# A change to a kernel

A Trainium2 kernel in raw Bass. Each change is traced through the code before it is run; then its result is given, and at the end why.

## The inputs

From the reference program:

~~~python
D_MODEL = 1024
BATCH = 1
SEQ = 512
DEPTH = 1
N_Q_HEADS = 16
N_KV_HEADS = 2
HEAD_DIM = 64
Q_PER_KV = N_Q_HEADS // N_KV_HEADS
WINDOW = 128
BLOCK = 128
ROPE_THETA = 500000.0
ROPE_DIM = HEAD_DIM // 4
ATTN_W = N_Q_HEADS * HEAD_DIM
KV_W = N_KV_HEADS * HEAD_DIM
CONV_CH = D_MODEL
CONV_WIDTH = 31
D_FF = 2816
PLE_DIM = 256
EPS = 1e-6
NEG_INF = -1e30
SPLIT_SIZES = (ATTN_W, KV_W, KV_W, 2 * CONV_CH, 2 * D_MODEL)
D_IN = sum(SPLIT_SIZES)
CHUNK = 64
MIX_WIDTH = D_MODEL
POOL_WIDTH = MIX_WIDTH // 2
POOL_WINDOWS = (2, 4, 8, 16)
POOL_GROUPS = len(POOL_WINDOWS)
POOL_GROUP_DIM = POOL_WIDTH // POOL_GROUPS
DN_WIDTH = MIX_WIDTH - POOL_WIDTH
DN_HEADS = 4
DN_HEAD_DIM = DN_WIDTH // DN_HEADS
CONV_K = 4
IN_COLS = POOL_WIDTH + 4 * DN_WIDTH + 2 * DN_HEADS
MEM_LEN = 256
XA_HEADS = 4
XA_HEAD_DIM = D_MODEL // XA_HEADS
D_FF_2 = 4 * D_MODEL
_drawn_inputs = setup_inputs
def setup_inputs(seed=0):
    out = dict(first_inputs(seed))
    for name, value in second_inputs(seed + 1).items():
        if name != "x":
            out[name + "_2"] = value
    return out
def setup_inputs(seed=0):
    import zlib
    import numpy as np
    out = dict(_drawn_inputs(seed))
    spreads = {}
    factors = {'q_norm': 8.0,
     'k_norm': 8.0,
     'sinks': 8.0,
     'dw_b': 4.417,
     'conv_ln_g': 2.899,
     'conv_ln_b': 8.0,
     'ffn2_norm': 2.922,
     'ple_gate_norm': 5.893,
     'a_log_2': 3.201,
     'dt_bias_2': 8.0,
     'dn_out_norm_g_2': 4.824,
     'norm_xattn_g_2': 8.0,
     'mem_norm_g_2': 8.0,
     'norm_mlp_g_2': 7.014}
    for name, (base, spread) in spreads.items():
        noise = np.random.default_rng([zlib.crc32(name.encode()), seed]).standard_normal(out[name].shape)
        drawn = base * np.exp(spread * noise) if base else spread * noise
        out[name] = __import__('jax').numpy.asarray(drawn.astype(out[name].dtype))
    for name, factor in factors.items():
        out[name] = (out[name] * factor).astype(out[name].dtype)
    return out
~~~

## The kernel

This version passes the check below. Parts that the changes do not touch are left out, as marked.

~~~python
import numpy as np
T, D = 512, 1024
EPS = 1e-6
NHEAD, NKV = 16, 2
DFF, DFF2, MEM = 2816, 4096, 256
DNH = 4
NEG = -1e30
def gain_layout():
    out, at = {}, 0
    for name, n in (("ffn1_norm", 8), ("mix_norm", 8), ("q_norm", 1), ("k_norm", 1), ("sinks", 16),
                    ("dw_w", 248), ("dw_b", 8), ("conv_ln_g", 8), ("conv_ln_b", 8), ("ffn2_norm", 8),
                    ("ple_norm", 8), ("ple_gate_norm", 8), ("norm_mix_g_2", 8), ("pool_scale_2", 4),
# ... lines 13 to 51 left out
    for lv in range(5):
# ... lines 53 to 71 left out
    def tick(self, kind, *names, by=1):
        kind = f"{self.tag}_{kind}"
        self.count[kind] = self.count.get(kind, 0) + by
        for name in names:
            assert name not in self.book.new, name
            self.book.new[name] = kind, self.count[kind]
        return self.sem(kind), by
    def wait_ge(self, *name):
        if self.book.known is None:
            return
        kind, value = self.book.known[name]
        if self.met.get(kind, 0) < value:
            self.met[kind] = value
            self.e.wait_ge(self.sem(kind), value)
def build(nc, io, book, plan):
# ... lines 87 to 91 left out
    MUL, ADD, SUB = ALU.mult, ALU.add, ALU.subtract
    GL, GN = gain_layout()
    ctx = ExitStack()
    with ctx:
# ... lines 96 to 112 left out
        RAWS, WS = 3, 3
        Hh, Hl = glob("Hh", [128, 8, T], F32R), glob("Hl", [128, 8, T], F32R)
        LOW = cursor[0]
# ... lines 116 to 122 left out
        scr = [glob(f"scr{i}", [128, T]) for i in range(6)]
        acc = glob("acc", [128, T])
        Rt = glob("Rt", [128, T])
        cg = glob("cg", [128, 261])
# ... lines 127 to 152 left out
        raw2 = [at(f"raw2{i}", PB + 56320 + 4096 * i, [128, 1024]) for i in range(2)]
        hi2 = at("hi2", PB + 64512, [128, 1024], F32R)
# ... lines 155 to 160 stand in the diff
        H2h, H2l = at("H2h", PB + 16384, [128, 8, T], F32R), at("H2l", PB + 32768, [128, 8, T], F32R)
        off = [PB]
# ... lines 163 to 168 left out
        qkv = ph2("qkv", [128, 12, 516])
        zt = ph2("zt", [128, 4, T])
        Xm, LT = at("Xm", LOW, [128, 4, 4, 128]), at("LT", LOW + 8192, [128, 4, 4, 128])
        XA = at("XA", LOW, [128, 16, 64])
        o_Tm = off[0]
        Tm = ph2("Tm", [128, 4, 4, 128])
# ... lines 175 to 177 left out
        aT = ph2("aT", [128, 4, 4, 128])
        rows = ph2("rows", [128, 2, T])
# ... lines 180 to 186 left out
        blk32 = lambda t: t.rearrange("p (m c) -> p m c", c=32)
        SL, TTs, Tms, Xs = (blk32(scr[i][:, :]) for i in range(4))
        LTm, TTm = (t.rearrange("p h b c -> p (h b) c") for t in (LT[:, :, :, :], TT[:, :, :, :]))
        masks32 = lambda lv: c2[:, 128 + 32 * lv:160 + 32 * lv].unsqueeze(1).to_broadcast([128, 16, 32])
# ... lines 191 to 206 left out
        def cols(name, n):
            if name not in small_at:
                small_at[name] = small_next[0]
                small_next[0] += n
                assert small_next[0] <= 512
            return small[:, small_at[name]:small_at[name] + n]
# ... lines 213 to 218 left out
        pieces, ends, held_by, bank_of, starts_at = [], {}, {}, {}, [0]
        ring = list(range(8))
# ... lines 221 to 231 left out
        def ps(key):
            return banks[bank_of[key]]
# ... lines 234 to 246 left out
        def tensor_program(pe):
            e = pe.e
            def take(key, pin=False):
                b = ring.pop(0)
                if not pin:
                    ring.append(b)
                bank_of[key] = b
                if b in held_by:
                    pe.wait_ge("free", held_by[b])
                held_by[b] = key
                return banks[b]
# ... lines 258 to 288 left out
            def begun(key, name, col, xh, xl, xn, pin=False):
# ... lines 290 to 305 left out
            def columns(key, src, into, nb=4, at_=0):
                for b in range(nb):
                    ins = e.matmul(into[:, at_ + b:at_ + b + 1], src[:, 128 * b:128 * b + 128], ones[:, 0:1], start=True, stop=True)
                ins.then_inc(*pe.tick("sums", ("cols", key)))
            def spread(key, c, up, pin=False):
                b = take(("R", key), pin)
                pe.wait_ge(*up)
                for k in range(c.shape[1]):
                    ins = e.matmul(b[:, 128 * k:128 * k + 128], c[:, k:k + 1].to_broadcast([128, 128]), ident, start=True, stop=True)
                ins.then_inc(*pe.tick("spread", ("spread", key)))
            def mean_row(key, *up, src=acc, c=260, n=T, pin=False):
                b = take(("R", key), pin)
                pe.wait_ge("ld", "cg")
                pe.wait_ge(*up)
                e.matmul(b[:, 0:n], cg[:, c:c + 1].to_broadcast([128, 128]), src[:, 0:n], start=True, stop=True).then_inc(*pe.tick("spread", ("spread", key)))
            def norm_row(name):
                mean_row(name, "sum", name, 7)
# ... lines 323 to 429 left out
            def pv(i):
                n, g = groups[i]
                b = take(("pv", i))
                first = 1 if n == 0 else 0
# ... lines 434 to 476 left out
            def conv4(i):
                gemm(("cv", i), "w_in_2", 0, 8, [(512 + 128 * i, 128)], Hh, Hl, "mix2")
            def other(what, i):
                gemm((what, i), "w_in_2", 0, 8, [({"pi": 0, "zg": 2048}[what] + 128 * i, 128)], Hh, Hl, "mix2")
            def qk_rows(*tiles):
                for i in tiles:
                    mean_row(("qk", i), "qk_sq", i, src=scr[3 + i % 3], c=128)
# ... lines 484 to 491 left out
            gemm("ab", "w_in_2", 0, 8, [(2560, 4), (None, 28), (2564, 4), (None, 92)], Hh, Hl, "mix2")
            conv4(0)
            qk_rows(4, 5)
            conv4(1)
            qk_rows(6, 7)
# ... lines 497 to 504 stand in the diff
            pe.wait_ge("drow")
            for b in range(4):
                sl = slice(128 * b, 128 * b + 128)
                e.matmul(bt2[:, 4 * b:4 * b + 4], brow[:, sl], cg[0:4, 0:4], start=True, stop=True)
                e.matmul(bt[:, 4 * b:4 * b + 4], grow[:, sl], cg[32:36, 32:36], start=True, stop=True)
                ins = e.matmul(bt[:, 16 + 4 * b:20 + 4 * b], drow[:, sl], cg[32:36, 32:36], start=True, stop=True)
            ins.then_inc(*pe.tick("sums", ("bt",)))
            other("pi", 2)
# ... lines 513 to 522 stand in the diff
                    sl, sq = slice(128 * blk, 128 * blk + 128), slice(4 + 128 * blk, 132 + 128 * blk)
                    ins = e.matmul(kk[:, sl], qkv[:, 4 + h, sq], qkv[:, 4 + h, sq], start=True, stop=True)
                ins.then_inc(*pe.tick("kk", ("kk", h)))
                pe.wait_ge("qk", h)
                for blk in range(4):
                    sl, sq = slice(128 * blk, 128 * blk + 128), slice(4 + 128 * blk, 132 + 128 * blk)
                    ins = e.matmul(kq[:, sl], qkv[:, 4 + h, sq], qkv[:, h, sq], start=True, stop=True)
                ins.then_inc(*pe.tick("kk", ("kq", h)))
# ... lines 531 to 550 left out
            def left_product(lv):
                pe.wait_ge("SL", 2)
                pe.wait_ge("SL3")
                pe.wait_ge("Tms", lv - 1)
                products32(("ix", lv), SL, Tms)
# ... lines 556 to 562 stand in the diff
                    turned(("vv", h), h, lambda blk: qkv[:, 8 + h, 4 + 128 * blk:132 + 128 * blk])
            def keys_turned(*heads):
                for h in heads:
                    turned(("kt", h), h, lambda blk: qkv[:, 4 + h, 4 + 128 * blk:132 + 128 * blk])
            z0 = zg(0)
# ... lines 568 to 633 left out
                        ins = e.matmul(b[c:c + 32, m, :], XA[64:128, 8 * half + m, c:c + 32], TTm[64:128, 8 * half + m, 64:128], start=True, stop=True)
                ins.then_inc(*pe.tick("inv", ("itt6", half)))
            z3(range(5, 8))
# ... lines 637 to 642 stand in the diff
                pe.wait_ge("TT6", h // 2)
                pe.wait_ge("vb", h)
                for blk in range(4):
                    ins = e.matmul(b[:, 128 * blk:128 * blk + 128], TT[:, h, blk, :], vb[:, h, blk, :], start=True, stop=True)
                ins.then_inc(*pe.tick("uw", ("u", h)))
                pe.wait_ge("kbg", h)
                for blk in range(4):
                    ins = e.matmul(c_[:, 128 * blk:128 * blk + 128], kbg[:, h, blk, :], TT[:, h, blk, :], start=True, stop=True)
                ins.then_inc(*pe.tick("uw", ("w", h)))
            def first_half(j):
# ... lines 653 to 664 stand in the diff
                if c:
                    b = take(("wS", c))
                    pe.wait_ge("wT", 3)
                    pe.wait_ge("St", c)
# ... lines 669 to 675 stand in the diff
                else:
                    pe.wait_ge("u_", 3)
                if c < 3:
                    b = take(("kv", c))
# ... lines 680 to 684 left out
                for h in range(4):
                    oo = o[:, 128 * h:128 * h + 128]
                    pe.wait_ge("qg", h)
                    pe.wait_ge("aT", h)
                    if c:
# ... lines 690 to 704 stand in the diff
                gemm(("xq", j), "w_xq_2", 0, 8, [(128 * j, 128)], Hh, Hl, "xq")
            def k_x(j):
# ... lines 707 to 820 left out
        def sync_program(sp):
# ... lines 822 to 825 left out
            def weights(upto):
                for i in range(before.get("at", 0), min(upto, len(plan))):
                    c, r = plan[i], i % RAWS
                    if i >= RAWS:
                        sp.wait_ge("whi", i - RAWS)
                        if not is_early(i - RAWS):
                            sp.wait_ge("wlo", i - RAWS)
                    n = c["n"]
                    src = io["w"][c["at"]:c["at"] + 128 * n].rearrange("(p f) -> p f", p=128)
                    e.dma_start(raw[r][:, 0:n], src).then_inc(*sp.tick(f"raw{r}", ("raw", i), by=16))
                    if is_early(i):
                        sp.wait_ge("kept", i)
                        sp.wait_ge("piece", i - WS)
                        e.dma_start(wlo[i % WS][:, 0:n].bitcast(F32), early_at(i)).then_inc(*sp.tick(f"lo{i % WS}", ("wlo", i), by=16))
                    before["at"] = i + 1
# ... lines 841 to 844 left out
            def make_early():
                for m, i in enumerate(early_pieces()):
# ... lines 847 to 851 left out
                    src = io["w"][c["at"]:c["at"] + 131072].rearrange("(p f) -> p f", p=128)
                    e.dma_start(raw2[m % 2][:, :], src).then_inc(*sp.tick(f"raw2{m % 2}", ("raw2", m), by=16))
# ... lines 854 to 865 left out
            sp.wait_ge("gemm", last_down("f1"))
            sp.wait_ge("kept", early_pieces()[-1])
            load("mask", P8[:, 0, :], io["mask"])
            weights(ends["cp", 7] + 2)
            sp.wait_ge("lo", "mo", 7)
# ... lines 871 to 876 stand in the diff
            weights(len(plan))
            for half in range(2):
                for j in (2, 4, 6, 0):
                    sp.wait_ge("out", j + 1, half)
                    e.dma_start(out_r[:, half, j:j + 2, :], y[:, half, j:j + 2, :]).then_inc(*sp.tick("out", ("stored", j, half), by=16))
            sp.wait_ge("stored", 0, 1)
        def scalar_program(act):
            e = act.e
            before = {}
            def weights(upto):
                for i in range(before.get("at", 0), min(upto, len(plan))):
                    n = plan[i]["n"]
                    act.wait_ge("raw", i)
                    if i >= WS:
                        act.wait_ge("piece", i - WS)
                    e.copy(whi[i % WS][:, 0:n], raw[i % RAWS][:, 0:n]).then_inc(*act.tick("whi", ("whi", i)))
                    before["at"] = i + 1
            def after(key):
                weights(ends[key] + 2)
# ... lines 896 to 912 left out
            def deviation(key, n, scale, *frees):
                act.wait_ge("cols", key)
                e.activation(cols(("sd", key), n), ps(("cols", frees[0] if frees else key))[:, 0:n], AF.Sqrt, bias=epsc, scale=scale).then_inc(
                    *act.tick("sd", ("sd", key), ("free", ("cols", frees[0] if frees else key))))
            def root_row(key, scale=1.0):
                b = ps(("R", key))[:, :]
                act.wait_ge("spread", key)
                e.activation(b, b, AF.Ln, bias=epsc, scale=scale).then_inc(*act.tick("sd", ("ln", key)))
                act.wait_ge("ln", key)
                e.activation(b, b, AF.Exp, scale=-0.5).then_inc(*act.tick("R", ("R", key)))
            def norm_row(name, prev, n=T):
                b = ps(("R", name))[:, 0:n]
                act.wait_ge("spread", name)
                e.activation(b, b, AF.Ln, bias=epsc, scale=1.0).then_inc(*act.tick("sd", ("ln", name)))
                act.wait_ge("ln", name)
                if prev:
                    act.wait_ge("R_done", prev)
                e.activation(Rt[:, 0:n], b, AF.Exp, scale=-0.5).then_inc(*act.tick("R", ("R", name), ("free", ("R", name))))
# ... lines 931 to 934 left out
                e.copy(Rt[:, 0:n], ps(("R", name))[:, 0:n]).then_inc(*act.tick("R", ("R", name), ("free", ("R", name))))
# ... lines 936 to 980 left out
                norm_tile("mix", "mix_norm", j, x[:, j, :], Hh)
# ... lines 982 to 1032 left out
            def soft(i):
# ... lines 1034 to 1041 left out
                for u in range(2):
                    for par in range(2):
                        h = 2 * u + par
                        b = ps(("sc", i, par))
                        ins = e.activation(P4[:, h, lo:256], b[:, 256 * u + lo:256 * u + 256], AF.Exp, bias=nm[:, h:h + 1],
                                           scale=fac[:, h:h + 1], accum_out=sm[:, h:h + 1])
# ... lines 1048 to 1124 left out
            for j in range(8):
# ... lines 1126 to 1130 left out
                if j == 0:
                    act.wait_ge("gemm", ("gb", 7))
                    act.wait_ge("spread", "ln_r")
# ... lines 1134 to 1145 stand in the diff
                    root_row("e")
                glu(tag, f)
            def to_gate(j):
                if j == 0:
                    act.wait_ge("gemm", ("f2", "d", 1, 7))
                    act.wait_ge("spread", "e")
# ... lines 1152 to 1168 left out
                norm_tile("mix2", "norm_mix_g_2", j, x[:, j, :], Hh)
# ... lines 1170 to 1183 left out
            def conv4(i):
                s = scr[i % 3][:, :] if i < 8 else vb[:, i - 8, :, :].rearrange("p b c -> p (b c)")
                act.wait_ge("cv_c", i)
                e.activation(qkv[:, i, 4:516], s, AF.Silu).then_inc(*act.tick("silu", ("cv", i)))
# ... lines 1188 to 1194 left out
            def qk_log(*tiles):
                for i in tiles:
                    act.wait_ge("spread", ("qk", i))
                    if i == 0:
                        act.wait_ge("qkv0")
                    e.activation(long(i), ps(("R", ("qk", i)))[:, :], AF.Ln, bias=epsc, scale=1.0).then_inc(
                        *act.tick("sd", ("ln", ("qk", i)), ("free", ("R", ("qk", i)))))
# ... lines 1202 to 1219 left out
            brow, grow, drow = rows[0:4, 0, :], rows[32:36, 0, :], rows[32:36, 1, :]
# ... lines 1221 to 1228 left out
            e.activation(a2, a2, AF.Exp, scale=-1.0).then_inc(*act.tick("ab", ("ab2",)))
            e.activation(ea[:, 0:1], alog, AF.Exp).then_inc(*act.tick("ab", ("ea",)))
            act.wait_ge("ab2")
            e.activation(a2, a2, AF.Ln, bias=1.0).then_inc(*act.tick("ab", ("ab3",)))
# ... lines 1233 to 1240 left out
            for i in (1, 2):
                conv4(i)
                qk_square(i)
            after(("pi", 0))
            conv4(3)
# ... lines 1246 to 1271 stand in the diff
            chunk(0)
            after(("cv", 8))
            chunk(1)
            after(("cv", 9))
# ... lines 1276 to 1278 left out
            for i in (8, 9, 10):
                conv4(i)
            for g in range(4):
                act.wait_ge("qg", 3)
# ... lines 1283 to 1291 stand in the diff
            e.copy(Xs[32:64, :, :], blk32(ps(("ix5",))[32:64, :])).then_inc(*act.tick("Xm", ("X5", 0)))
            after(("zg", 2))
# ... lines 1294 to 1296 left out
            e.activation(XA[32:64, :, 0:32], blk32(ps(("y5",))[32:64, :]), AF.Copy, scale=-1.0).then_inc(*act.tick("Xm", ("TA5",)))
            act.wait_ge("ix6", 0)
            e.copy(XA[64:128, 0:8, :], ps(("ix6", 0))[64:128, :].rearrange("p (m c) -> p m c", c=64)).then_inc(*act.tick("Xm", ("X6", 0), ("free", ("ix6", 0))))
            act.wait_ge("itt6", 0)
            e.activation(TTm[0:64, 0:8, 64:128], ps(("itt6", 0))[0:64, :].rearrange("p (m c) -> p m c", c=64), AF.Copy, scale=-1.0).then_inc(
# ... lines 1302 to 1305 left out
            def pool_out(g):
                act.wait_ge("gemm", ("po", g))
                act.wait_ge("pl", 3)
                e.activation(scr[po[g]][:, :], ps(("po", g))[:, :], AF.Copy, scale=gcol("pool_scale_2", g)).then_inc(
# ... lines 1310 to 1316 left out
            for h in range(4):
                act.wait_ge("u", h)
                e.copy(flat(u_, h), ps(("u", h))[:, :]).then_inc(*act.tick("u", ("u_", h), ("free", ("u", h))))
            for g in range(4):
                pool_high(g)
            weights(ends["w2", 0, "first"] + 1)
# ... lines 1323 to 1332 stand in the diff
                e.copy(Ydh[:, :, 128 * c:128 * c + 128], scr[4 + c % 2][:, :].rearrange("p (h c) -> p h c", h=4)).then_inc(*act.tick("hi", ("ydh", c), *names))
            for c in range(4):
                if c >= 2:
                    after(("w2", c - 2, "first"))
# ... lines 1337 to 1345 left out
            for j in range(8):
                after(("w2", j))
                act.wait_ge("x", "w2", j)
# ... lines 1349 to 1357 left out
            def soft_x(h):
# ... lines 1359 to 1362 left out
                for n in range(4):
                    ins = e.activation(P[h % 2][:, n, :], ps(("xs", h, n // 2))[:, 256 * (n % 2):256 * (n % 2) + 256], AF.Exp,
                                       bias=nm[:, n:n + 1], scale=cols("r16", 4)[:, n:n + 1], accum_out=sm[:, n:n + 1])
# ... lines 1366 to 1377 left out
            def v_x(half):
                act.wait_ge("gemm", ("xv", half))
                act.wait_ge("r", "mem")
                for a in range(2):
                    e.activation(vm[:, a, 512 * half:512 * half + 512], ps(("xv", half, a))[:, :], AF.Copy,
                                 scale=cols(("r", "mem"), 2)[:, a:a + 1]).then_inc(
# ... lines 1384 to 1464 left out
                e.copy(Rt[:, 256 * half:256 * half + 256], ps(("R", ("pool", half)))[:, 0:256]).then_inc(*act.tick("R", ("R", ("pool", half))))
# ... lines 1466 to 1472 left out
        def vector_program(dve):
            e = dve.e
            before = {}
            def weights(upto):
                for i in range(before.get("at", 0), min(upto, len(plan))):
                    n = plan[i]["n"]
                    h, src = whi[i % WS][:, 0:n], raw[i % RAWS][:, 0:n]
                    if not is_early(i):
                        dve.wait_ge("raw", i)
                        dve.wait_ge("whi", i)
                        if i >= WS:
                            dve.wait_ge("piece", i - WS)
                        e.tensor_tensor(wlo[i % WS][:, 0:n], src, h.bitcast(F32), SUB).then_inc(*dve.tick("wlo", ("wlo", i)))
                    before["at"] = i + 1
# ... lines 1487 to 1494 left out
            def after(key):
                weights(ends[key] + 2)
# ... lines 1497 to 1499 left out
            def add_square(name, j, n=T):
                dve.wait_ge("sq", name, j)
                if j > 1:
                    dve.wait_ge("sum", name, j - 1)
                e.tensor_tensor(acc[:, 0:n], acc[:, 0:n], scr[3 + j % 2][:, 0:n], ADD).then_inc(*dve.tick("sum", ("sum", name, j)))
# ... lines 1505 to 1512 left out
            def reciprocal(key, n):
                dve.wait_ge("sd", key)
                e.reciprocal(cols(("r", key), n), cols(("sd", key), n)).then_inc(*dve.tick("r", ("r", key)))
                return cols(("r", key), n)
# ... lines 1517 to 1566 left out
                        norm_tile("mix", "mix_norm", j, x[:, j, :], Hh, Hl)
# ... lines 1568 to 1570 left out
            def conv(n):
                for j, k in taps[taps_done[0]:taps_done[0] + n]:
                    a = cacc[j % 2][:, :]
                    src, wk = upad[:, j, 2 + k:2 + k + T], gcol("dw_w", 31 * j + k)
# ... lines 1575 to 1656 left out
                    e.tensor_tensor(kd[:, :], kr[:, :], ps(("R", "k"))[:, :], MUL).then_inc(*dve.tick("head", ("kd",), ("free", ("R", "k"))))
# ... lines 1658 to 1727 left out
            mu_bank = lambda: ps(("R", "ln_mu"))[:, :]
            def center(j):
                dve.wait_ge("spread", "ln_mu")
# ... lines 1731 to 1733 left out
            def ln_r(j):
                u = upad[:, j, 32:544]
                dve.wait_ge("R", "ln_r")
                names = [("ln", j)] + ([("free", ("R", "ln_r"))] if j == 7 else [])
                e.tensor_tensor(u, u, ps(("R", "ln_r"))[:, :], MUL).then_inc(*dve.tick("ln", *names))
# ... lines 1739 to 1741 left out
            after(("gb", 2))
            gate_b(2)
# ... lines 1744 to 1749 stand in the diff
                if 4 <= j < 7:
                    for i in range(3 * j - 12, min(3 * j - 9, 8)):
# ... lines 1752 to 1758 stand in the diff
                for i in range(3 * j - 12, min(3 * j - 9, 8)) if j > 3 else ():
                    ln_r(i)
# ... lines 1761 to 1778 left out
            for j in range(8):
# ... lines 1780 to 1782 left out
                dve.wait_ge("sq", "mix", j)
                add_x("wo", j, ("x", "f1", 2, j))
                norm_tile("f2", "ffn2_norm", j, x[:, j, :], Hh, Hl)
            for j in range(8):
                after(("pl", j))
# ... lines 1788 to 1793 stand in the diff
                dve.wait_ge("R", "e")
                dve.wait_ge("sq", "e", 7)
                e.scalar_tensor_tensor(out=eb[:, j, :], in0=eb[:, j, :], scalar=gcol("ple_norm", j), in1=ps(("R", "e"))[:, :], op0=MUL, op1=MUL).then_inc(
                    *dve.tick("eb", *names))
            for what, b in ffn_order("f2"):
# ... lines 1799 to 1804 left out
                for j in range(8) if what == "down" else ():
# ... lines 1806 to 1809 left out
                    if b == 2:
                        dve.wait_ge("x", "f2", 2, j)
# ... lines 1812 to 1844 left out
            flat = lambda t, h: t[:, h, :, :].rearrange("p b c -> p (b c)")
            def conv4_in(i):
                dve.wait_ge("R", "mix2")
                dve.wait_ge("gemm", ("cv", i))
                times_R(qkv[:, i, 4:516], ps(("cv", i))[:, :], "cv", ("cv_r", i), ("free", ("cv", i)))
            def conv4(i):
                s = scr[i % 3][:, :] if i < 8 else flat(vb, i - 8)
                dve.wait_ge("cv_r", i)
                if i == 4:
                    dve.wait_ge("qkv0")
                for k in range(4):
                    src, wk = qkv[:, i, 1 + k:513 + k], gcol("conv_w_2", 4 * i + k)
                    if k == 0:
                        if i < 8 and i not in (4, 5, 6):
                            dve.wait_ge("cv", {7: 4, 0: 6, 1: 7, 2: 5, 3: 0}[i])
                        ins = e.tensor_scalar(s, src, wk, None, MUL)
                    else:
                        dve.wait_ge("cv_k", i, k - 1)
                        ins = e.scalar_tensor_tensor(out=s, in0=src, scalar=wk, in1=s, op0=MUL, op1=ADD)
                    ins.then_inc(*dve.tick("cv", ("cv_k", i, k), *([("cv_c", i)] if k == 3 else [])))
            def unit_qk(i):
                sc = 128.0 ** -0.5 if i < 4 else 1.0
                dve.wait_ge("R", ("qk", i))
                e.scalar_tensor_tensor(out=qkv[:, i, 4:516], in0=qkv[:, i, 4:516], scalar=sc, in1=long(i), op0=MUL, op1=MUL).then_inc(*dve.tick("qk", ("qk", i)))
# ... lines 1869 to 1879 left out
            brow, grow, drow = rows[0:4, 0, :], rows[32:36, 0, :], rows[32:36, 1, :]
# ... lines 1881 to 1897 left out
            ins.then_inc(*dve.tick("ab", ("ab_g",)))
            gv, dv = (r_.rearrange("p (c t) -> p c t", t=128) for r_ in (grow, drow))
            dve.wait_ge("ab_g")
            e.tensor_tensor(dv, gv[:, :, 127:128].to_broadcast([4, 4, 128]), gv, SUB).then_inc(*dve.tick("ab", ("drow",)))
# ... lines 1902 to 1909 left out
            conv4(3)
            tc = cols("tc", 96)
            def tcol(what, h):
                a = {"beta": 0, "dec": 64, "beg": 80}[what]
# ... lines 1914 to 1937 stand in the diff
                dve.wait_ge("spread", ("qk", 3))
                e.tensor_tensor(Xs, SL, masks32(0), MUL).then_inc(*dve.tick("held", ("held", 0)))
                dve.wait_ge("held", 0)
# ... lines 1941 to 1952 stand in the diff
                e.tensor_tensor(TTs, TTs, blk32(ps(("itt", lv))[:, :]), SUB).then_inc(*dve.tick("TT", ("TTs", lv), ("free", ("itt", lv))))
                dve.wait_ge("TTs", lv)
                e.transpose(scr[2][:, :], scr[1][:, :]).then_inc(*dve.tick("TT", ("Tms", lv)))
            def window(g):
                w = 2 << g
                two, sh = (flat(Tm, 2), flat(Tm, 3)), 1
                for lv in range(g + 1):
                    s, p = two[lv % 2], two[(lv + 1) % 2]
                    if lv == 0:
# ... lines 1962 to 1964 left out
                        if g:
                            dve.wait_ge("pl", g - 1)
                        e.tensor_tensor(s, up[:, g, 16:528], up[:, g, 15:527], ADD).then_inc(*dve.tick("pool", ("pool", g, lv)))
                    else:
                        dve.wait_ge("pool", g, lv - 1)
# ... lines 1970 to 1994 left out
            window(1)
            after(("pi", 2))
# ... lines 1997 to 2035 stand in the diff
            zgate(1)
            pool_low_part(2)
            left32(3)
# ... lines 2039 to 2051 left out
            e.tensor_copy(Xs[96:128, :, :], blk32(ps(("ix5",))[96:128, :])).then_inc(*dve.tick("Xm", ("X5", 1), ("free", ("ix5",))))
# ... lines 2053 to 2074 left out
            for h in range(4):
                dve.wait_ge("w", h)
                e.tensor_copy(flat(wT, h), ps(("w", h))[:, :]).then_inc(*dve.tick("wT", ("wT", h), ("free", ("w", h))))
            def pool_low(g):
                dve.wait_ge("po", g)
                low(Ypl[:, g, :], scr[(4, 5, 2, 3)[g]][:, :], Yph[:, g, :], "yp", g)
            def on_unit(c):
# ... lines 2082 to 2084 left out
                    dve.wait_ge("z", h)
                dve.wait_ge("o", c)
                if c >= 2:
# ... lines 2088 to 2094 stand in the diff
                dve.wait_ge("on", c)
                dve.wait_ge("ydh", c)
                names = [("lo", "yd", h) for h in range(4)] if c == 3 else []
                e.tensor_tensor(Ydl[:, :, sl], s3, Ydh[:, :, sl].bitcast(F32), SUB).then_inc(*dve.tick("lo", ("ydl", c), *names))
            def new_state(c):
# ... lines 2100 to 2104 left out
                else:
                    dve.wait_ge("o", c - 1)
                    dve.wait_ge("St", c)
                    for h in range(4):
                        ins = e.scalar_tensor_tensor(out=nxt[:, h, :], in0=cur[:, h, :], scalar=eglast[:, 4 * h + c:4 * h + c + 1],
# ... lines 2110 to 2132 stand in the diff
                after(("w2", j))
                dve.wait_ge("sq", "mix2", j)
                add_x("w2", j, ("x", "pg", j))
# ... lines 2136 to 2138 left out
            def k_x(j):
                names = [("kT", j), ("free", ("xk", j))] + ([("R_done", "mem")] if j == 7 else [])
                dve.wait_ge("R", "mem")
# ... lines 2142 to 2274 left out
                    e.tensor_copy(SL[s, 4 * h:4 * h + 4, :], LT[s, h, :, s]).then_inc(*pool.tick("SL", ("SL", h, a), *([("SL", h)] if a == 3 else [])))
# ... lines 2276 to 2319 left out
def declare(nc, arrays):
    from concourse import mybir
    io = {n: nc.dram_tensor(f"in_{n}", a, mybir.dt.float32, kind="ExternalInput").ap() for n, a in arrays.items()}
    io["out"] = nc.dram_tensor("out_0", (128, 8 * T), mybir.dt.float32, kind="ExternalOutput").ap()
    return io
def kernel(**inputs):
# ... lines 2326 to 2347 left out
    first = Book(None)
    nc = bacc.Bacc("TRN2", target_bir_lowering=False, num_devices=1)
    plan = build(nc, declare(nc, {**shapes, "w": (1 << 27,)}), first, None)
    weights = {n: a[n].reshape(-1, a[n].shape[-1]) for n in {c["name"] for c in plan}}
    weights["attn_proj"] = weights["attn_proj"].reshape(2, 8, 64, D).transpose(1, 0, 2, 3).reshape(D, D)
    w = []
    for c in plan:
        rows = weights[c["name"]][128 * c["row"]:128 * (c["row"] + c["nk"])]
# ... lines 2356 to 2365 left out
~~~

## The check

Each version is built for the chip and then run in the instruction-level simulator with its race detector on. The run must end, and the outputs must be finite and agree with the reference within bounds. A version can fail by a data race, a semaphore race, a deadlock, NaN or inf, wrong values, a read of memory that it has not written, or a refusal by the build. The simulator fills memory that was never written with NaN and refuses most reads of bytes that still belong to an earlier tile. The race detector takes semaphore waits and drains, with what follows from them, as order. Queue order serves between TensorE's matmuls and transposes, except in the row-tile case below; on another engine it does not order a compute instruction's write after an earlier compute instruction's read, whatever the distance. It also counts as data races, when nothing orders them, two engines on one PSUM bank and 32-partition quadrant, reads included; two matmuls from different row tiles of one tiling mode into one bank and quadrant; and two Pool instructions in which different Q7 cores both read or both write the same 16 partitions, the cores being counted from each operand's start partition. A wait on an engine's compute instruction covers its earlier compute instructions. Most reads of SBUF or PSUM bytes last written under another tensor's name are refused, padding included.

## Change 1, to the kernel above

~~~diff
--- before.py
+++ after.py
@@ -155,6 +155,7 @@
         lo2 = [at(f"lo2{i}", PB + 68608 + 4096 * i, [128, 1024], F32R) for i in range(2)]
         early = ("w_in", "attn_proj", "conv_proj")
         lo_d = nc.dram_tensor("low_parts", (58 * 131072,), F32).ap()
+        rows_d = nc.dram_tensor("rows_kept", (8 * 512,), F32).ap()
         pin = at("pin", PB + 50176, [128, 2, T])
         ph, pl = at("ph", PB + 54272, [128, 2, T], F32R), at("pl", PB + 58368, [128, 2, T], F32R)
         eb = at("eb", PB + 62464, [128, 8, T])
@@ -497,8 +498,9 @@
             conv4(2)
             conv4(3)
             other("pi", 0)
-            qk_rows(0, 1, 2)
+            qk_rows(0, 1)
             other("pi", 1)
+            qk_rows(2)
             brow, grow, drow = rows[0:4, 0, :], rows[32:36, 0, :], rows[32:36, 1, :]
             bt, bt2 = take("bt"), take("bt2")
             pe.wait_ge("brow")
@@ -513,10 +515,6 @@
             qk_rows(3)
             other("pi", 3)
             def chunk(h):
-                bg = take(("bg", h))
-                e.matmul(bg[:, :], cg[32:36, 32 + h:33 + h].to_broadcast([4, 128]), grow, start=True, stop=True).then_inc(*pe.tick("rows", ("bg", h)))
-                bb = take(("bb", h))
-                e.matmul(bb[:, :], cg[0:4, h:h + 1].to_broadcast([4, 128]), brow, start=True, stop=True).then_inc(*pe.tick("rows", ("bb", h)))
                 kk, kq = take(("kk", h)), take(("kq", h))
                 pe.wait_ge("qk", 4 + h)
                 for blk in range(4):
@@ -556,7 +554,7 @@
             def right_product(lv):
                 pe.wait_ge("Xs", lv)
                 products32(("itt", lv), Xs, TTs)
-            zg = lambda i: begun(("zg", i), "w_in_2", 2048 + 128 * i, Hh, Hl, "mix2")
+            zg = lambda i: begun(("zg", i), "w_in_2", 2048 + 128 * i, Hh, Hl, "mix2", pin=i == 3)
             def values_turned(*heads):
                 for h in heads:
                     pe.wait_ge("cv", 8 + h)
@@ -637,6 +635,7 @@
             i_p, wp_h, wp_l = piece("w_pool_2", 0, 4, [(0, 128)])
             for g in range(4):
                 pool_out(g)
+            ring.append(bank_of["zg", 3])
             pe.wait_ge("TT5", 0)
             for h in range(4):
                 b, c_ = take(("u", h)), take(("w", h))
@@ -653,12 +652,8 @@
                 gemm(("w2", j), "w_out_2", 0, 4, [(128 * j, 128)], Yph, Ypl, "yp", part="first")
             def second_half(j):
                 gemm(("w2", j), "w_out_2", 4, 4, [(128 * j, 128)], Ydh, Ydl, "yd", part="last")
-            def on_columns(c):
-                b = take(("cols", ("on", c)))
-                pe.wait_ge("on_sq", c)
-                columns(("on", c), scr[c % 2], b)
-            def on_spread(c):
-                spread(("on", c), cols(("r", ("on", c)), 4), ("r", ("on", c)))
+            def on_row(c):
+                mean_row(("on", c), "on_sq", c, src=scr[c % 2], c=128)
             for c in range(4):
                 cur, v_ = St[c % 2], vn[c % 2]
                 new = lambda h: u_[:, h, 0, :] if c == 0 else v_[:, h, :]
@@ -669,7 +664,7 @@
                     for h in range(4):
                         ins = e.matmul(b[:, 128 * h:128 * h + 128], wT[:, h, c, :], cur[:, h, :], start=True, stop=True)
                     ins.then_inc(*pe.tick("rule", ("wS", c)))
-                    on_columns(c - 1)
+                    on_row(c - 1)
                     if c >= 2:
                         first_half(c - 2)
                     pe.wait_ge("vn", c)
@@ -690,15 +685,13 @@
                         e.matmul(oo, cur[:, h, :], qkv[:, h, 4 + 128 * c:132 + 128 * c], start=True, stop=False)
                     ins = e.matmul(oo, new(h), aT[:, h, c, :], start=c == 0, stop=True)
                 ins.then_inc(*pe.tick("rule", ("o", c)))
-                if c:
-                    on_spread(c - 1)
             first_half(2)
-            on_columns(3)
+            on_row(3)
             first_half(3)
-            on_spread(3)
             first_half(4)
-            for j in range(8):
-                if j >= 5:
+            first_half(5)
+            for j in range(8):
+                if j >= 6:
                     first_half(j)
                 second_half(j)
             def q_x(j):
@@ -871,6 +864,20 @@
             load("p", pin[:, :, :], io["p"].rearrange("(j p) t -> p j t", p=128))
             weights(ends[last_down("f2")] + 2)
             load("c2", c2[:, :], io["c2"])
+            weights(ends["cv", 2] + 4)
+            sp.wait_ge("brow")
+            e.dma_start(rows_d[0:2048].rearrange("(h t) -> h t", h=4), rows[0:4, 0, :]).then_inc(*sp.tick("rows_b", ("rows_d", 0), by=16))
+            sp.wait_ge("ab_g")
+            e.dma_start(rows_d[2048:4096].rearrange("(h t) -> h t", h=4), rows[32:36, 0, :]).then_inc(*sp.tick("rows_g", ("rows_d", 1), by=16))
+            weights(ends["cv", 2] + 5)
+            sp.wait_ge("rows_d", 0)
+            sp.wait_ge("rows_d", 1)
+            for h in range(4):
+                e.dma_start(Xm[:, h, :, :].rearrange("p b c -> p (b c)"), rows_d[2048 + 512 * h:2560 + 512 * h].partition_broadcast(128)).then_inc(
+                    *sp.tick(f"bg{h}", ("bg", h), by=16))
+                e.dma_start(LT[:, h, :, :].rearrange("p b c -> p (b c)"), rows_d[512 * h:512 + 512 * h].partition_broadcast(128)).then_inc(
+                    *sp.tick(f"bb{h}", ("bb", h), by=16))
+                weights(ends["cv", 2] + 6 + h)
             weights(ends["w2", 7] + 2)
             sp.wait_ge("gemm", ("w2", 7))
             load("mem", mem[:, :, :], io["mem"].rearrange("(j p) t -> p j t", p=128))
@@ -1134,12 +1141,14 @@
                 norm_tile("f2", "ffn2_norm", j, x[:, j, :], Hh)
             for j in range(8):
                 after(("pl", j))
-                if j == 3:
-                    norm_row("f2", "mix")
+            norm_row("f2", "mix")
+            weights(ends["pl", 7] + 3)
             for j in range(8):
                 act.wait_ge("eb", j)
                 if j == 0:
                     act.wait_ge("spread", "f2")
+                if j == 5:
+                    weights(ends["pl", 7] + 4)
                 squares("e", j, eb[:, j, :])
             def glu_e(tag, f):
                 if f == 1:
@@ -1246,26 +1255,29 @@
             qk_square(3)
             tc = cols("tc", 96)
             after(("pi", 1))
+            qk_log(0, 1)
             act.wait_ge("bt")
             e.copy(tc[:, 0:16], ps("bt2")[:, 0:16]).then_inc(*act.tick("tc", ("tc0",), ("free", "bt2")))
             e.copy(tc[:, 16:48], ps("bt")[:, 0:32]).then_inc(*act.tick("tc", ("tc1",)))
             after(("pi", 2))
-            qk_log(0, 1, 2, 3)
+            qk_log(2, 3)
             after(("pi", 3))
             qk_root(0, 1, 2, 3)
             e.activation(tc[:, 48:80], ps("bt")[:, 0:32], AF.Exp).then_inc(*act.tick("tc", ("tc",), ("free", "bt")))
             flat = lambda t, h: t[:, h, :, :].rearrange("p b c -> p (b c)")
             def chunk(h):
                 act.wait_ge("bg", h)
+                if h >= 2:
+                    act.wait_ge("pl", 3)
+                e.activation(flat(Tm, h), flat(Xm, h), AF.Exp).then_inc(*act.tick("decay", ("eg", h)))
                 act.wait_ge("tc1")
+                act.wait_ge("eg", h)
                 for blk in range(4):
                     g = 16 + 4 * blk + h
-                    ins = e.activation(Xm[:, h, blk, :], ps(("bg", h))[:, 128 * blk:128 * blk + 128], AF.Relu, bias=tc[:, g:g + 1], scale=-1.0)
+                    ins = e.activation(Xm[:, h, blk, :], Xm[:, h, blk, :], AF.Relu, bias=tc[:, g:g + 1], scale=-1.0)
                 ins.then_inc(*act.tick("decay", ("dt", h)))
                 act.wait_ge("dt", h)
                 e.activation(flat(Xm, h), flat(Xm, h), AF.Exp, scale=-1.0).then_inc(*act.tick("decay", ("decay", h)))
-                act.wait_ge("pl", 3)
-                e.activation(flat(Tm, h), ps(("bg", h))[:, :], AF.Exp).then_inc(*act.tick("decay", ("eg", h), ("free", ("bg", h))))
             def zgate(i):
                 act.wait_ge("zg_r", i)
                 e.activation(zt[:, i, :], zt[:, i, :], AF.Silu).then_inc(*act.tick("silu", ("z", i)))
@@ -1283,9 +1295,9 @@
                 act.wait_ge("pl", g)
                 high(pool_h[:, g, :], up[:, g, 16:528], "pool", g)
             after(("cv", 11))
-            conv4(11)
             zgate(0)
             after(("zg", 0))
+            conv4(11)
             zgate(1)
             after(("zg", 1))
             act.wait_ge("ix5")
@@ -1323,10 +1335,10 @@
             def on_square(c):
                 act.wait_ge("o", c)
                 if c >= 2:
-                    act.wait_ge("cols", ("on", c - 2))
+                    act.wait_ge("spread", ("on", c - 2))
                 e.activation(scr[c % 2][:, :], ps(("o", c))[:, :], AF.Square).then_inc(*act.tick("sq", ("on_sq", c)))
             def on_high(c):
-                deviation(("on", c), 4, 1.0 / 128)
+                root_row(("on", c), 1.0 / 128)
             def yd_high(c):
                 act.wait_ge("on", c)
                 names = [("hi", "yd", h) for h in range(4)] if c == 3 else []
@@ -1744,6 +1756,8 @@
             conv(7)
             for j in range(8):
                 after(("ap", j))
+                if j == 7:
+                    add_square("lnv", 7)
                 gate_a(j)
                 if j < 3:
                     conv(7 if j < 2 else 248)
@@ -1752,7 +1766,6 @@
                         center(i)
                         if i > 1:
                             add_square("lnv", i - 1)
-            add_square("lnv", 7)
             for j in range(3, 8):
                 after(("gb", j))
                 gate_b(j)
@@ -1788,6 +1801,8 @@
                 dve.wait_ge("gemm", ("pl", j))
                 e.tensor_copy(eb[:, j, :], ps(("pl", j))[:, :]).then_inc(*dve.tick("eb", ("eb", j), ("free", ("pl", j))))
             for j in range(1, 8):
+                if j in (2, 6):
+                    weights(ends["pl", 7] + (3 if j == 2 else 4))
                 add_square("e", j)
             def unit(j):
                 names = [("e", j)] + ([("free", ("R", "e"))] if j == 7 else [])
@@ -1914,24 +1929,6 @@
                 return tc[:, a:a + 16].rearrange("p (b h) -> p b h", h=4)[:, :, h].unsqueeze(2).to_broadcast([128, 4, 128])
             p4 = lambda key: ps(key)[:, :].rearrange("p (b c) -> p b c", b=4)
             eglast = cols("eglast", 16)
-            def chunk(h):
-                dt_, eg, L3, a3 = flat(Xm, h), flat(Tm, h), flat(LT, h), flat(aT, h)
-                dve.wait_ge("eg", h)
-                e.tensor_copy(eglast[:, 4 * h:4 * h + 4], eg.rearrange("p (c t) -> p c t", t=128)[:, :, 127]).then_inc(*dve.tick("decay", ("el", h)))
-                dve.wait_ge("kk", h)
-                e.tensor_tensor(L3, dt_, ps(("kk", h))[:, :], MUL).then_inc(*dve.tick("chunk", ("L0", h), ("free", ("kk", h))))
-                dve.wait_ge("bb", h)
-                dve.wait_ge("L0", h)
-                e.tensor_tensor(L3, L3, ps(("bb", h))[:, :], MUL).then_inc(*dve.tick("chunk", ("L", h), ("free", ("bb", h))))
-                if h == 3:
-                    dve.wait_ge("L", h)
-                    for a in range(4):
-                        s = slice(32 * a, 32 * a + 32)
-                        ins = e.tensor_copy(SL[s, 12:16, :], LT[s, 3, :, s])
-                    ins.then_inc(*dve.tick("SL3", ("SL3",)))
-                dve.wait_ge("kq", h)
-                e.tensor_tensor(a3, dt_, ps(("kq", h))[:, :], MUL).then_inc(*dve.tick("chunk", ("a0", h), ("free", ("kq", h))))
-                e.tensor_tensor(qkv[:, h, 4:516], qkv[:, h, 4:516], eg, MUL).then_inc(*dve.tick("chunk", ("qg", h)))
             def first32():
                 dve.wait_ge("SL", 2)
                 dve.wait_ge("SL3")
@@ -1941,12 +1938,37 @@
                 e.tensor_tensor(TTs, id32, Xs, SUB).then_inc(*dve.tick("TT", ("TTs", 0)))
                 dve.wait_ge("TTs", 0)
                 e.transpose(scr[2][:, :], scr[1][:, :]).then_inc(*dve.tick("TT", ("Tms", 0)))
+            def left32(lv):
+                dve.wait_ge("ix", lv)
+                e.tensor_tensor(Xs, blk32(ps(("ix", lv))[:, :]), masks32(lv), MUL).then_inc(*dve.tick("Xm", ("Xs", lv), ("free", ("ix", lv))))
+            def chunk(h):
+                dt_, eg, L3, a3 = flat(Xm, h), flat(Tm, h), flat(LT, h), flat(aT, h)
+                dve.wait_ge("eg", h)
+                e.tensor_copy(eglast[:, 4 * h:4 * h + 4], eg.rearrange("p (c t) -> p c t", t=128)[:, :, 127]).then_inc(*dve.tick("decay", ("el", h)))
+                dve.wait_ge("kk", h)
+                dve.wait_ge("bb", h)
+                e.tensor_tensor(L3, L3, ps(("kk", h))[:, :], MUL).then_inc(*dve.tick("chunk", ("L0", h), ("free", ("kk", h))))
+                dve.wait_ge("L0", h)
+                dve.wait_ge("decay", h)
+                e.tensor_tensor(L3, L3, dt_, MUL).then_inc(*dve.tick("chunk", ("L", h)))
+                if h == 3:
+                    dve.wait_ge("L", h)
+                    for a in range(4):
+                        s = slice(32 * a, 32 * a + 32)
+                        ins = e.tensor_copy(SL[s, 12:16, :], LT[s, 3, :, s])
+                    ins.then_inc(*dve.tick("SL3", ("SL3",)))
+                if h == 3:
+                    after(("cv", 10))
+                    first32()
+                    conv4_in(11)
+                dve.wait_ge("kq", h)
+                e.tensor_tensor(a3, dt_, ps(("kq", h))[:, :], MUL).then_inc(*dve.tick("chunk", ("a0", h), ("free", ("kq", h))))
+                if h == 3:
+                    left32(1)
+                e.tensor_tensor(qkv[:, h, 4:516], qkv[:, h, 4:516], eg, MUL).then_inc(*dve.tick("chunk", ("qg", h)))
             def zgate(i):
                 dve.wait_ge("gemm", ("zg", i))
                 times_R(zt[:, i, :], ps(("zg", i))[:, :], "zg", ("zg_r", i), ("free", ("zg", i)), *([("R_done", "mix2")] if i == 3 else []))
-            def left32(lv):
-                dve.wait_ge("ix", lv)
-                e.tensor_tensor(Xs, blk32(ps(("ix", lv))[:, :]), masks32(lv), MUL).then_inc(*dve.tick("Xm", ("Xs", lv), ("free", ("ix", lv))))
             def right32(lv):
                 dve.wait_ge("itt", lv)
                 dve.wait_ge("TTs", lv - 1)
@@ -1997,39 +2019,35 @@
             pool_in(2)
             window(2)
             after(("pi", 3))
+            unit_qk(0)
+            unit_qk(1)
             pool_in(3)
             window(3)
             conv4_in(8)
             conv4(8)
-            unit_qk(0)
-            unit_qk(1)
             chunk(0)
             after(("cv", 8))
+            unit_qk(2)
+            unit_qk(3)
             conv4_in(9)
             conv4(9)
-            unit_qk(2)
-            unit_qk(3)
             chunk(1)
             after(("cv", 9))
             conv4_in(10)
             conv4(10)
             chunk(2)
             chunk(3)
-            first32()
-            after(("cv", 10))
             def pool_low_part(g):
                 low(pool_l[:, g, 16:528], up[:, g, 16:528], pool_h[:, g, :], "pool", g)
             def masked(h):
                 dve.wait_ge("a0", h)
                 e.tensor_tensor(aT[:, h, :, :], aT[:, h, :, :], inclT.unsqueeze(1).to_broadcast([128, 4, 128]), MUL).then_inc(*dve.tick("aT", ("aT", h)))
-            conv4_in(11)
             after(("cv", 11))
-            left32(1)
-            conv4(11)
             right32(1)
             zgate(0)
+            left32(2)
             after(("zg", 0))
-            left32(2)
+            conv4(11)
             pool_low_part(0)
             pool_low_part(1)
             right32(2)
@@ -2088,7 +2106,7 @@
                     dve.wait_ge("ydh", c - 2)
                 e.scalar_tensor_tensor(out=s3, in0=ps(("o", c))[:, :].rearrange("p (h c) -> p h c", h=4), scalar=gcol("dn_out_norm_g_2"), in1=zt[:, :, sl],
                                        op0=MUL, op1=MUL).then_inc(*dve.tick("on", ("on_z", c), ("free", ("o", c))))
-                dve.wait_ge("spread", ("on", c))
+                dve.wait_ge("R", ("on", c))
                 dve.wait_ge("on_z", c)
                 e.tensor_tensor(scr[4 + c % 2][:, :], scr[4 + c % 2][:, :], ps(("R", ("on", c)))[:, :], MUL).then_inc(
                     *dve.tick("on", ("on", c), ("free", ("R", ("on", c)))))
@@ -2110,23 +2128,25 @@
                                                      in1=ps(("kv", c))[:, 128 * h:128 * h + 128], op0=MUL, op1=ADD)
                 ins.then_inc(*dve.tick("St", ("St", c + 1), ("free", ("kv", c))))
             new_state(0)
-            for g in range(4):
-                pool_low(g)
-            weights(ends["w2", 0, "first"] + 1)
+            pool_low(0)
             for c in range(1, 4):
                 dve.wait_ge("wS", c)
                 if c >= 3:
                     dve.wait_ge("o", c - 2)
                 e.tensor_tensor(vn[c % 2][:, :, :], u_[:, :, c, :], ps(("wS", c))[:, :].rearrange("p (h c) -> p h c", h=4), SUB).then_inc(
                     *dve.tick("vn", ("vn", c), ("free", ("wS", c))))
-                reciprocal(("on", c - 1), 4)
+                if c == 1:
+                    pool_low(1)
                 if c < 3:
                     new_state(c)
+                if c == 1:
+                    pool_low(2)
+                    pool_low(3)
+                    weights(ends["w2", 0, "first"] + 1)
                 if c >= 2:
                     after(("w2", c - 2, "first"))
                 on_unit(c - 1)
             after(("w2", 2, "first"))
-            reciprocal(("on", 3), 4)
             after(("w2", 3, "first"))
             on_unit(3)
             for j in range(8):
~~~

### Trace

1. Hunks in order.
   - `rows_d`: a new DRAM tensor of 4096 floats.
   - PE: `qk_rows(2)` moves after `pi` 1; the `bg`/`bb` broadcast matmuls and their two banks go. `zg` 3 is pinned and returned by `ring.append`.
   - PE: `on_row` (one bank) replaces `on_columns` plus `on_spread`; `first_half(5)` moves forward.
   - SP: two stores of `rows`, eight broadcast loads into `Xm` and `LT`, semaphores `rows_b`, `rows_g`, `bg0..3`, `bb0..3`.
   - ACT: `norm_row("f2")` later, extra `weights`; `qk_log` split; `chunk` reads `Xm`; `conv4(11)` later; `root_row` for `on`.
   - DVE: `lnv` 7 earlier; extra `weights`; `chunk`, `first32`, `left32`, `unit_qk`, `conv4(11)`, `pool_low` reordered; `reciprocal` gone.

2. DRAM round trip. The stores follow `sp.wait_ge("brow")` and `sp.wait_ge("ab_g")`. PE's old broadcast used the same rows, and `drow` reads `grow` after `ab_g`, so these values are final. The loads follow both `rows_d` waits, each at a full 16 on its own semaphore. Row h lands as [128, 512] in `Xm[:, h]` (g) and `LT[:, h]` (beta), 2 KiB per partition. The Trainium skill on DMA allows a source to repeat, and here only the source does. Each of the eight loads has its own semaphore, so none can fill another's count.

3. Is the DMA into LOW too early for older users? `ab_g` comes from the `ab` gemm, which needs the second-layer input, so preceding PE and ACT work is ordered. What else lies at LOW apart from `XA`, and what `long(i)` names, is left out. In the old text ACT wrote `Xm` with no wait on `unit_qk(0)`, so `long` was not `Xm`; for `LT` the lines do not settle it.

4. SP progress. Let e be `ends["cv",2]`, one piece per 128-column gemm. `weights(e+4)` ends with piece e+3 and needs whi/wlo of e. The last broadcasts (h=3) follow piece e+7, which needs whi and wlo of e+4. `after(("pi",1))` supplies them on ACT and DVE before any chunk waits `bg`. No cycle appears here.

5. ACT `chunk`. `Exp(Xm)` into `Tm` waits `bg`; the in-place Relu waits `eg`, so its write follows that read; the second Exp waits `dt`. For h = 0 and 1 the `pl` 3 wait is dropped. `window` uses `two = (flat(Tm, 2), flat(Tm, 3))`, exactly the tiles h = 2 and 3, which keep it. `eg` is now earlier than the decay; does DVE read an unfinished `Xm`? `dve.wait_ge("decay", h)` stands before the multiply, and covers `a3` too.

6. DVE `chunk`. `L3` = LT(beta)·kk, after `bb` and `kk`, then times decay after `L0` and `decay`. The product is the old one in another order. Each multiply has one PSUM input.

7. Bank order around qk: qk0, qk1, pi1, qk2, bt, bt2, pi2, qk3, pi3. With eight banks pi3 reuses qk0's, freed by `qk_log(0, 1)` after `after(("pi", 1))`. `unit_qk(0)` before `pool_in(3)` waits for `qk_root`, which needs spread qk 3; PE issues that before pi3 and without any later DVE step.

8. Head 3: `first32`, `conv4_in(11)`, `a0`, `left32(1)`, `qg`. ACT holds `after(("cv", 11))` behind `qg` 3. Does ix 1 need a piece later than zg 0? `after(("cv", 10))` supplies cv 11 and zg 0; PE calls `zg(0)` directly after the helper definitions. The order of the products there is left out. DVE `conv4(11)` now follows `left32(2)`, so `values_turned` of head 3 must come after ix 2 on PE; that order is left out too. The printed lines show no cycle.

9. The `zg` 3 pin: one take leaves seven banks in the ring, and `ring.append(bank_of["zg", 3])` restores the eighth. `held_by` still names it, so the next taker waits its `free`.

10. `on_row`. Column 128 of `cg` serves the qk sums with scale 1.0, hence ones; `root_row(("on", c), 1.0 / 128)` gives (sum/128 + eps)^-0.5 in place. DVE waits `("R", ("on", c))` and frees the bank. Square reuse of `scr[c % 2]` waits `spread` c−2, the matmul that read it.

11. Banks in the recurrence. Were `first_half` banks not held, the old order would already put R 2 into the bank of the open `w2` 0, so they are taken out of rotation. From kv0=A: o0 B, wS1 C, R0 D, kv1 E, o1 F, wS2 G, R1 H, w2-0 A, kv2 B, o2 C, wS3 D, R2 E, w2-1 F, o3 G, w2-2 H, R3 B, w2-3 C, w2-4 D, w2-5 E. Bank E needs `on_unit(2)`, which DVE runs in trip c=3. Six stay open, and G and B remain for 6 and 7. `after(("w2", 3, "first"))` supplies pieces 4 and 5; `after(("w2", 0))` supplies the second half of 0 before its wait.

12. `pool_low` moved. It reads scr 4, 5, 2, 3; `on_unit` writes 4 and 5. DVE queue order does not cover write after read. `pool_low(0)` precedes `vn` 1, which PE waits on before issuing kv 1, and `new_state(1)` consumes kv 1; that orders `on_unit(0)`. `pool_low(1)` precedes the `St` 2 tick; PE's wS 2 waits it and DVE waits wS 2 before `on_unit(1)`. The low parts are all issued in trip 1, before `first_half(0)` is needed in trip 2.

13. FFN weights. Piece `ends["pl",7]+2` needs only piece pl 7. The +4 call needs the first f2 piece done before squares 5; a row mean of `e` ahead of it on PE would block, but `root_row("e")` stands in `glu_e` at f == 1. `lnv` 7 needs its square, and `center(7)` was issued at j = 6.

14. Weighing. No certain fault is found. The riskiest new access is the DMA into `Xm`/`LT`, closed for its data by `sp.wait_ge("rows_d", 1)` and for its consumers by `bg`, `bb` and `decay`. Remaining doubt lies in the unseen PE order around ix 2 and in what shares LOW. The forecast is a pass.

Verdict before the run: it passes the check (chance of passing: 75 in 100).

### Result

The version passed the check. It also gave the right result on a Trainium2 chip.

## Why change 1 passed

A near version deadlocked:

~~~text
DeadlockException: Deadlock detected!
simulate(): machine quiescent with 27 timeline(s) still parked — deadlock:
  core 0 I-12037: parked on SemWait { wait: SyncWait { sync_type: semaphore, id: 102, ant_name: Some("s_act_whi"), wait_mode: sem_ge_imm, wait_value: Some(238), wait_reg: None }, receive_overhead_ns: 0 }
  core 0 I-14302: parked on SemWait { wait: SyncWait { sync_type: semaphore, id: 135, ant_name: Some("s_dve_cv"), wait_mode: sem_ge_imm, wait_value: Some(60), wait_reg: None }, receive_overhead_ns: 8 }
[cut]
~~~

From that version to this one:

~~~diff
--- before.py
+++ after.py
@@ -1296,7 +1296,7 @@
                 high(pool_h[:, g, :], up[:, g, 16:528], "pool", g)
             after(("cv", 11))
-            conv4(11)
             zgate(0)
             after(("zg", 0))
+            conv4(11)
             zgate(1)
             after(("zg", 1))
~~~

Change 1 moves the Vector engine's `conv4(11)` behind `after(("zg", 0))`. That call waits on `whi` for each piece whose low part it makes, and ScalarE writes `whi` in its own `after(("zg", 0))`. ScalarE's `conv4(11)` waits on `cv_c` 11, the last tap of the Vector `conv4(11)`. The line that keeps this right is ScalarE's `conv4(11)`, now placed after `after(("zg", 0))`: the weights are copied before that wait.

The near version leaves it before `zgate(0)`. ScalarE then waits for the Vector `conv4(11)`, and the Vector engine waits in `after(("zg", 0))` for a copy that ScalarE has not reached. The message fits: one timeline is parked on `s_act_whi` at 238, another on `s_dve_cv` at 60. Twelve `conv4_in` ticks (if `times_R`, not printed, ticks once) plus 12 × 4 taps make 60, the last tap of `conv4(11)`. The message names no engines. In the printed code only ScalarE's `conv4(11)` waits for that tap, so I-14302 is likely ScalarE. I-12037 may be the Vector engine, but SP's `weights` waits on `whi` too, and the message does not settle which of them it is.

The kernel before change 1 had the Vector `conv4(11)` ahead of `after(("zg", 0))`, so the early ScalarE wait was harmless there. The rule comes from the code: each engine runs its program in order, so crossed waits never end.

The trace in hindsight. The forecast was right, but the trace did not close the place where the near version broke. Step 8 came closest: it saw Vector `conv4(11)` behind `left32(2)` but tested it only against `values_turned`, never against ScalarE's `conv4(11)` and the `whi` copies in `after(("zg", 0))`. Step 14 named the DMA into `Xm`/`LT` as riskiest; the closest deadlock shown was this crossed wait.

Two sentences are inexact, without effect on the verdict. Step 6 says that each multiply has one PSUM input, but the multiply of `L3` by `dt_` has none. Step 12 says that the low parts are all issued in trip 1, but `pool_low(0)` is issued before the loop. Steps 3 and 8 rested on left-out lines, as they say. Step 11 rested on an inference from the old order that open `w2` banks leave the ring, and step 13 on the unseen place of the `e` row mean. The run settles the doubts about LOW and the PE order around ix 2 for this version; the chip result was also right.

To carry over. When a step that one engine waits for is moved behind a weight-feeding call, find the waiting engine's own feeding call and check that it stands before that wait.
